# A change to a kernel

A Trainium2 kernel in raw Bass. Each change is traced through the code before it is run; then its result is given, and at the end why.

## The inputs

From the reference program:

~~~python
D_MODEL = 1024
BATCH = 1
SEQ = 1024
DEPTH = 2
CHUNK = 64
CONV_W = 4
EPS = 1e-6
F32 = jnp.float32
GDN_HEADS = 4
GDN_DK = 128
GDN_DV = 128
GDN_W = GDN_HEADS * GDN_DV
SSD_HEADS = 16
SSD_P = 64
SSD_N = 128
SSD_GROUPS = 2
SSD_W = SSD_HEADS * SSD_P
RET_HEADS = 4
RET_DK = 128
RET_DV = 128
RET_W = RET_HEADS * RET_DV
ROPE_BASE = 10000.0
MIX_W = GDN_W + SSD_W + RET_W
GDN_SIZES = [GDN_HEADS * GDN_DK, GDN_HEADS * GDN_DK, GDN_W, GDN_W, GDN_HEADS, GDN_HEADS]
SSD_SIZES = [SSD_W, SSD_GROUPS * SSD_N, SSD_GROUPS * SSD_N, SSD_W, SSD_HEADS]
RET_SIZES = [RET_HEADS * RET_DK, RET_HEADS * RET_DK, RET_W, RET_W]
IN_SIZES = GDN_SIZES + SSD_SIZES + RET_SIZES
N_IN = sum(IN_SIZES)
GDN_CONV_CH = 2 * GDN_HEADS * GDN_DK + GDN_W
SSD_CONV_CH = SSD_W + 2 * SSD_GROUPS * SSD_N
kernel_name = "hybrid_gdn_ssd_retention_parallel_groups"
_drawn_inputs = setup_inputs
def setup_inputs(seed: int = 0) -> dict:
    key = jax.random.key(seed)
    ks = jax.random.split(key, 16)
    nrm = jax.random.normal
    def inv_softplus_dt(k, shape):
        dt = jnp.exp(jax.random.uniform(k, shape, F32, np.log(1e-3), np.log(1e-1)))
        return dt + jnp.log(-jnp.expm1(-dt))
    return {
        "x": nrm(ks[0], (BATCH, SEQ, D_MODEL), F32),
        "pre_norm": 1.0 + 0.05 * nrm(ks[1], (DEPTH, D_MODEL), F32),
        "post_norm": 1.0 + 0.05 * nrm(ks[2], (DEPTH, D_MODEL), F32),
        "w_in": nrm(ks[3], (DEPTH, D_MODEL, N_IN), F32) * D_MODEL ** -0.5,
        "gdn_conv": nrm(ks[4], (DEPTH, CONV_W, GDN_CONV_CH), F32) * CONV_W ** -0.5,
        "gdn_A_log": jnp.log(jax.random.uniform(ks[5], (DEPTH, GDN_HEADS), F32, 1.0, 16.0)),
        "gdn_dt_bias": inv_softplus_dt(ks[6], (DEPTH, GDN_HEADS)),
        "gdn_norm": 1.0 + 0.05 * nrm(ks[7], (DEPTH, GDN_DV), F32),
        "ssd_conv": nrm(ks[8], (DEPTH, CONV_W, SSD_CONV_CH), F32) * CONV_W ** -0.5,
        "ssd_conv_b": 0.02 * nrm(ks[9], (DEPTH, SSD_CONV_CH), F32),
        "ssd_A_log": jnp.log(jax.random.uniform(ks[10], (DEPTH, SSD_HEADS), F32, 1.0, 16.0)),
        "ssd_dt_bias": inv_softplus_dt(ks[11], (DEPTH, SSD_HEADS)),
        "ssd_D": 1.0 + 0.1 * nrm(ks[12], (DEPTH, SSD_HEADS), F32),
        "ssd_norm": 1.0 + 0.05 * nrm(ks[13], (DEPTH, SSD_W), F32),
        "ret_norm": 1.0 + 0.05 * nrm(ks[14], (DEPTH, RET_DV), F32),
        "w_out": nrm(ks[15], (DEPTH, MIX_W, D_MODEL), F32) * MIX_W ** -0.5,
    }
def setup_inputs(seed=0):
    import zlib
    import numpy as np
    out = dict(_drawn_inputs(seed))
    spreads = {}
    factors = {'gdn_norm': 2.947, 'ret_norm': 3.054, 'ssd_conv_b': 3.076}
    for name, (base, spread) in spreads.items():
        noise = np.random.default_rng([zlib.crc32(name.encode()), seed]).standard_normal(out[name].shape)
        drawn = base * np.exp(spread * noise) if base else spread * noise
        out[name] = __import__('jax').numpy.asarray(drawn.astype(out[name].dtype))
    for name, factor in factors.items():
        out[name] = (out[name] * factor).astype(out[name].dtype)
    return out
~~~

## The kernel

This version passes the check below. Parts that the changes do not touch are left out, as marked.

~~~python
from contextlib import ExitStack
import numpy as np
import concourse.bass as bass
from concourse import mybir
ALU = mybir.AluOpType
ACT = mybir.ActivationFunctionType
F32 = mybir.dt.float32
P = 128
D, SEQ, DEPTH = 1024, 1024, 2
HALF = 512
NT = HALF // P
KD = D // P
PARTS = DEPTH * SEQ // HALF
EPS = 1e-6
GH, SH, RH = 4, 16, 4
SG, SP = 2, 64
HG = SH // SG
DK = 128
NDEC = GH + SH
NSM = GH + NDEC
LEVELS = 7
TAPS = 4
GROUPS = 4
PC = 256
N_GDN_PC, N_GZ, N_BC, N_SZ, N_SX, N_RET = 6, 2, 2, 2, 2, 8
PIECES = ([("gz", i) for i in range(N_GZ)] + [("gdn", i) for i in range(N_GDN_PC)] + [("bc", i) for i in range(N_BC)]
          + [(k, g, i) for g in range(SG) for k, n in (("sz", N_SZ), ("sx", N_SX)) for i in range(n)]
          + [("ret", i) for i in range(N_RET)])
AT = {piece: i for i, piece in enumerate(PIECES)}
W_RING = 3
SLOTS = 2
MIX_BANKS = (2, 3, 4, 5, 6)
LAM = [1.0 - 2.0 ** (-5.0 - h) for h in range(RH)]
C_ID, C_UP, C_LOW, C_ONE, C_LEV = 0, 128, 256, 384, 512
C_DM = C_LEV + LEVELS * 128
C_QD = C_DM + RH * 128
C_KD = C_QD + RH * 128
C_PW = C_KD + RH
C_ZERO = C_PW + 8
C_END = C_ZERO + 4
ROPE = NT * (DK // 2 + DK)
Q_CONV, Q_BIAS, Q_PRE, Q_MIX = 0, 96, 108, 116
Q_END = Q_MIX + 16
R_A, R_DT, R_D, R_END = 0, NDEC, 2 * NDEC, 2 * NDEC + SH
# ... lines 45 to 61 left out
    half = DK // 2
# ... lines 63 to 71 left out
def mixing_steps(p):
    out = [("gdn_decay", p, h) for h in range(GH)]
    for h in range(GH):
        out += [("gdn_turn", p, h), ("gdn_back", p, h), ("gdn_gram", p, h), ("gdn_x0", p, h)]
        for k in range(1, LEVELS):
            out += [("gdn_p", p, h, k), ("gdn_xx", p, h, k)]
        out.append(("gdn_w", p, h))
        for c in range(NT):
            out += [("gdn_v", p, h, c), ("gdn_o", p, h, c)]
        out.append(("gdn_fin", p, h))
    out.append(("mix_turn", p, 0))
    out.append(("bc_turn", p))
    for g in range(SG):
        out.append(("x_turn", p, g))
        out.append(("ssd_l", p, g, 0))
        for c in range(NT):
            out += [("ssd_l", p, g, c + 1)] * (c + 1 < NT) + [("ssd_y", p, g, c)]
        out.append(("mix_turn", p, 1 + g))
    for h in range(RH):
        out += [("ret_turn", p, h), ("ret_s", p, h)] + [("ret_o", p, h, c) for c in range(NT)] + [("ret_fin", p, h)]
    out.append(("mix_turn", p, 3))
    return out
def make_plan():
    mix = [s for p in range(PARTS) for s in mixing_steps(p)]
    plan, done, at = [], set(), [0]
    outs = []
    def emit(s):
        plan.append(s)
        done.add(s)
    def ready(s):
        kind, p = s[0], s[1]
        after = lambda i, half: ("proj", p, i + half, 1 - half, 3)
        need = {"gdn_turn": lambda: after(AT["gdn", (3 * s[2] + 2) // 2], (3 * s[2] + 2) % 2),
                "gdn_decay": lambda: ("small2", p), "gdn_fin": lambda: ("proj", p, AT["gz", N_GZ - 1], 1, 3),
                "bc_turn": lambda: after(AT["bc", N_BC - 1], 1),
                "x_turn": lambda: after(AT["sx", s[2], N_SX - 1], 1),
                "ret_turn": lambda: ("proj", p, AT["ret", 2 * s[2] + 1], 1, 3)}.get(kind)
        return need is None or need() in done
    def mix_one(between=True):
        s = mix[at[0]]
        if not ready(s):
            return False
        if s[0] == "mix_turn" and outs:
            if not between:
                return False
            flush_outs(len(outs))
        at[0] += 1
        emit(s)
        if s[0] == "mix_turn":
            outs.extend(("out", s[1], s[2], n, t) for n in range(2) for t in range(NT))
            if s[2] == GROUPS - 1:
                outs.extend(("final", s[1], t) for t in range(NT))
        return True
    def mix_until(s):
        while s not in done:
            assert mix_one(), (s, mix[at[0]])
    def flush_outs(n):
        while outs and n:
            emit(outs.pop(0))
            n -= 1
    for p in range(PARTS):
        if p >= 2:
            while ("final", p - 2, NT - 1) not in done:
                mix_until(("mix_turn", p - 2, 3))
                flush_outs(99)
        for t in range(NT):
            if ("scale", p, t) not in done:
                emit(("scale", p, t))
            if t:
                mix_one()
            emit(("norm", p, t))
        mix_one()
        emit(("small", p))
        mix_one()
        mix_one()
        emit(("small2", p))
        for i, piece in enumerate(PIECES):
            for half in range(2):
                for s in frees(p, i, half):
                    mix_until(s)
                flush_outs(2)
                if i == len(PIECES) - 1 and p + 1 < PARTS:
                    if p >= 1:
                        while ("final", p - 1, NT - 1) not in done:
                            mix_until(("mix_turn", p - 1, 3))
                            flush_outs(99)
                    emit(("scale", p + 1, half))
                for q in range(4):
                    emit(("proj", p, i, half, q))
                    mix_one(q == 3)
    while at[0] < len(mix):
        assert mix_one()
        flush_outs(2)
    flush_outs(99)
    return plan
def slot_of(p, i, half):
    kind = PIECES[i][0]
    if kind == "gdn":
        return 10 * p + (2 * PIECES[i][1] + half) // 3
    if kind == "sx":
        return 10 * p + 4 + PIECES[i][1]
    if kind == "ret":
        return 10 * p + 6 + PIECES[i][1] // 2
    return None
def slot_reader(n):
    p, j = divmod(n, 10)
    if j < 4:
        return ("gdn_turn", p, j)
    if j < 6:
        return ("x_turn", p, j - 4)
    return ("ret_o", p, j - 6, NT - 1)
def gate_of(p, i):
    kind = PIECES[i][0]
    return {"gz": 4 * p, "sz": 4 * p + 1 + (PIECES[i][1] if kind == "sz" else 0), "ret": 4 * p + 3}.get(kind)
def frees(p, i, half):
    need = []
    n = slot_of(p, i, half)
    if n is not None and n >= SLOTS:
        need.append(slot_reader(n - SLOTS))
    g = gate_of(p, i)
    if g is not None and g >= 2:
        need.append(("mix_turn", (g - 2) // 4, (g - 2) % 4))
    if PIECES[i][0] == "bc" and p:
        need.append(("ssd_y", p - 1, SG - 1, NT - 1))
    return need
def bank_uses(step):
# ... lines 198 to 216 left out
    if k == "mix_turn":
        return [("mix", (*step, t)) for t in range(NT)]
    if k == "bc_turn":
        return [("mix", (*step, j, g)) for g in range(SG) for j in range(2)]
    if k == "x_turn":
        return [("mix", (*step, c)) for c in range(NT)]
    if k == "ssd_l":
        return [("mix", (*step, j)) for j in range(2)]
    if k == "ssd_y":
        return [("mix", (*step, j)) for j in "yzw"]
    if k == "ret_turn":
        return [("mix", (*step, j)) for j in "qk"]
    if k == "ret_s":
        return [("mix", step)]
    if k == "ret_o":
        return ([("o", ("ret_oo", *step[1:3]))] if step[3] == 0 else []) + [("mix", step)]
    return []
def hybrid_kernel(nc, x, w_in, w_small, w_out, cons, rope, pars, rows, post_norm, out):
    plan = make_plan()
# ... lines 236 to 243 left out
    x1 = nc.dram_tensor("x_mid", (SEQ, D), F32, kind="Internal").ap()
    with ExitStack() as ctx:
        def sb(name, *shape):
            return ctx.enter_context(nc.sbuf_tensor(name, [P, *shape], F32))
        def sem(name):
            return ctx.enter_context(nc.semaphore(name))
        ps = ctx.enter_context(nc.psum_tensor("ps", [P, 8, 512], F32))
# ... lines 251 to 264 left out
        bc = sb("bc", 4, HALF)
        gate = sb("gate", 2, NT, 512)
# ... lines 267 to 269 left out
        st_s = sb("st_s", SG, 512)
        st_r = sb("st_r", RH, P)
        small = sb("small", 2, NT, NSM)
        beta = sb("beta", 2, NT, GH)
        dt = sb("dt", 2, NT, NDEC)
        dg = sb("dg", 2, NT, NDEC)
        dec = sb("dec", 2, 3, NT, NDEC)
        sm_t = sb("sm_t", 6, NT * NDEC)
        ss = sb("ss", 16)
        rs = sb("rs", 16)
        sc = sb("sc", 6, NT)
        gss = sb("gss", 8)
        xss = sb("xss", 4)
        xrs, ssr, frs = sb("xrs", 2), sb("ssr", 2), sb("frs", 2)
        xf = sb("xf", D)
        xfin = xf[:]
        wk = sb("wk", 12, NT, P)
        et = sb("et", GH, NT, P)
        vnew = sb("vnew", 2, P)
        junk = sb("junk", 2, 512)
        kh, kb, qh, qe, kbe, kdc, vb, kT, kbT, qT, qeT = (wk[:, i] for i in range(11))
        X, XT, PP, wT, bT0, bT1, aT, att = kh, kb, qh, qh, qe, kT, kbT, qT
        lg2 = sb("lg2", 1024)
        flat = wk[:, :, :, :].rearrange("p a c n -> p (a c n)")
        bt = flat[:, 0:1024].rearrange("p (g c n) -> p g c n", g=SG, c=NT)
        gT = flat[:, 1024:2048].rearrange("p (g c n) -> p g c n", g=SG, c=NT)
        xt = flat[:, 2048:4096].rearrange("p (c n) -> p c n", c=NT)
        aU = flat[:, 4096:5120]
        LGs = (flat[:, 5120:6144], lg2[:])
        xdt, xw, xD, yy = (et[:, i].rearrange("p c n -> p (c n)") for i in range(4))
# ... lines 300 to 306 left out
        wsm_in = sem("small_loaded")
        x_in = [sem(f"x_loaded{i}") for i in range(2)]
        xf_in = [sem(f"xf_loaded{i}") for i in range(2)]
        x_stored = sem("x_stored")
        rope_in, post_in = sem("rope_loaded"), sem("post_loaded")
        act_step, dve_step, pool_step = sem("act_step"), sem("dve_step"), sem("pool_step")
        names = ["nega_ready", "x_squares", "x_mean", "x_rstd", "x_normed", "sm_abs", "sm_exp", "sm_beta_exp", "sm_decays",
                 "conv_done", "silu_done", "gdn_squares", "gdn_sums", "gdn_rstd", "gdn_gu", "gdn_masks", "gdn_xt", "gdn_attn",
                 "gdn_used", "o_squares", "o_mean", "o_rstd", "o_mixed", "ssd_au", "ssd_lg", "ssd_xdt", "ssd_xw", "ssd_xd",
                 "ssd_state", "ssd_ygated", "ssd_squares", "ssd_mean", "ssd_rstd", "ssd_mixed", "ret_rot", "ret_sum", "ret_kd",
                 "gdn_state", "ret_state", "f_squares", "f_mean", "f_rstd", "f_scaled", "f_done", "mix_read", "gdn_done",
                 "states_clear", "bt_free"]
        S = {n: sem(n) for n in names}
        ident = con[:, C_ID:C_ID + P]
        upper = con[:, C_UP:C_UP + P]
        lower = con[:, C_LOW:C_LOW + P]
        ones = con[:, C_ONE:C_ONE + P]
        pw = con[:, C_PW:C_PW + 8]
        def bank(tag):
            return ps[:, bank_of[tag], :]
        def bank4(tag, n=NT):
            return bank(tag).rearrange("p (c n) -> p c n", c=n)
        def wait_filled(eng, tag):
            eng.wait_ge(filled[bank_of[tag]], use_of[tag] + 1)
        def wait_emptied(eng, tag):
            eng.wait_ge(emptied[bank_of[tag]], use_of[tag] + 1)
        def empty(ins, tag):
            ins.then_inc(emptied[bank_of[tag]], 1)
        def over_rows(a, n=NT):
            return a.unsqueeze(1).broadcast_to([P, n, a.shape[1]])
        def over_cols(a, m=P):
            return a.unsqueeze(2).broadcast_to([P, a.shape[1], m])
        def slot_view(n, h):
            return slot[:, n % SLOTS, :]
# ... lines 341 to 354 left out
        def piece_no(p, j):
            return order[("in", p, j)] if not isinstance(j, tuple) else order[("out", p, *j)]
# ... lines 357 to 373 left out
        def ssd_before(s):
            m = NT * (SG * s[1] + s[2]) + s[3] - 1
            return ("ssd_y", m // (NT * SG), m // NT % SG, m % NT)
        def slot_wait(eng, n):
            if n is None or n < SLOTS:
                return
            r = slot_reader(n - SLOTS)
            if r[0] == "gdn_turn":
                wait_filled(eng, (*r, "v"))
            elif r[0] == "x_turn":
                wait_filled(eng, (*r, NT - 1))
            else:
                wait_filled(eng, r)
        def gate_wait(eng, G):
            if G >= 2:
                wait_filled(eng, ("mix_turn", (G - 2) // 4, (G - 2) % 4, NT - 1))
        def x_rows(p, t):
            r = (p % 2) * HALF + t * P
            return (x if p < 2 else x1)[r:r + P, :]
        @block.sync
        def _(sp):
# ... lines 395 to 398 left out
            for s in plan:
                k, p = s[0], s[1]
                if k == "norm" and s[2] == 0:
                    if p:
                        wait_filled(sp, ("small", p - 1))
                    sp.dma_start(wsm[:], w_small[p // 2]).then_inc(wsm_in, 16)
                if k == "scale":
# ... lines 406 to 421 left out
        def loaded_piece(eng, n):
            eng.wait_ge(w_in_sem[n % W_RING], 16 * (n // W_RING + 1))
        @block.tensor
        def _(pe):
            last_use = {}
            def opened(tag):
                if use_of[tag]:
                    pe.wait_ge(emptied[bank_of[tag]], use_of[tag])
                return bank(tag)
            def close(ins, tag):
                ins.then_inc(filled[bank_of[tag]], 1)
            def mm(o, a, b, start=True, stop=True):
                return nc.tensor.matmul(o, a, b, start=start, stop=stop)
            def turn(o, a):
                return nc.tensor.transpose(o, a, ident)
            pe.wait_ge(loaded, 16 * (1 + 2 * DEPTH))
            for s in plan:
# ... lines 439 to 514 left out
                elif k == "gdn_back":
                    h = s[2]
                    wait_emptied(pe, ("gdn_turn", p, h, "k"))
                    for j, src in enumerate((kh, kb, qh, qe)):
                        if j == 2:
                            wait_emptied(pe, ("gdn_turn", p, h, "q"))
                        tag = (*s, j)
                        b = opened(tag)
# ... lines 523 to 525 left out
                elif k == "gdn_gram":
                    h = s[2]
                    for j, src in enumerate((kbT, qT)):
                        wait_emptied(pe, ("gdn_back", p, h, j + 1))
                        tag = (*s, j)
                        b = opened(tag)
# ... lines 532 to 541 left out
                elif k == "gdn_p":
                    h, lv = s[2], s[3]
                    wait_emptied(pe, ("gdn_x0", p, h) if lv == 1 else ("gdn_xx", p, h, lv - 1, 1))
                    pe.wait_ge(S["gdn_masks"], (LEVELS - 1) * (GH * p + h) + lv)
                    b = opened(s)
# ... lines 547 to 582 left out
                elif k == "gdn_o":
# ... lines 584 to 586 left out
                    if c == 0:
                        opened(oo)
                        wait_emptied(pe, ("gdn_back", p, h, 3))
                        pe.wait_ge(S["gdn_attn"], GH * p + h + 1)
                    o = bank(oo)[:, c * P:(c + 1) * P]
# ... lines 592 to 595 left out
                    if c == NT - 1:
                        close(i, oo)
                    b = opened(s)[:, 0:P]
                    close(mm(b, kdc[:, c, :], vnew[:, c % 2, :]), s)
                elif k == "mix_turn":
                    G = 4 * p + s[2]
                    if s[2] in (0, 3):
                        pe.wait_ge(S["o_mixed"], 8 * p + (4 if s[2] == 0 else 8))
                    else:
                        pe.wait_ge(S["ssd_mixed"], NT * (SG * p + s[2]))
                    for t in range(NT):
                        tag = (*s, t)
                        b = opened(tag)
                        for j in range(4):
                            i = turn(b[:, j * P:(j + 1) * P], gate[:, G % 2, t, j * P:(j + 1) * P])
                        close(i, tag)
                elif k == "bc_turn":
                    pe.wait_ge(S["silu_done"], 24 * p + 16)
                    for g in range(SG):
# ... lines 615 to 636 left out
                    m = NT * (SG * p + g) + c
                    pe.wait_ge(S["ssd_au"], m + 1)
                    for j in range(2):
                        tag = (*s, j)
                        close(mm(opened(tag), lower, aU[:, j * 512:(j + 1) * 512]), tag)
                elif k == "ssd_y":
                    g, c = s[2:]
                    m = NT * (SG * p + g) + c
                    first = p % 2 == 0 and c == 0
                    pe.wait_ge(S["ssd_lg"], m + 1)
                    LG = LGs[m % 2]
                    tag = (*s, "y")
                    b = opened(tag)
                    for j in range(HG):
                        i = mm(b[:, j * SP:(j + 1) * SP], LG[:, j * P:(j + 1) * P], xdt[:, j * SP:(j + 1) * SP])
                    close(i, tag)
                    tag = (*s, "z")
                    b = opened(tag)
                    if first:
                        pe.wait_ge(S["states_clear"], p // 2 + 1)
                    elif c or p % 2:
                        pe.wait_ge(S["ssd_state"], m if c else m - NT + 0)
                    close(mm(b, bc[:, 2 + g, c * P:(c + 1) * P], st_s[:, g, :]), tag)
                    tag = (*s, "w")
                    b = opened(tag)
                    pe.wait_ge(S["ssd_xw"], m + 1)
                    close(mm(b, bt[:, g, c, :], xw), tag)
                elif k == "ret_turn":
                    h = s[2]
                    pe.wait_ge(S["ret_rot"], 2 * (RH * p + h) + 2)
                    v = slot[:, (10 * p + 6 + h) % SLOTS, 0:1024].rearrange("p (t q n) -> p t q n", t=NT, q=2)
                    for j, name in enumerate("qk"):
# ... lines 669 to 673 left out
                elif k == "ret_s":
                    h = s[2]
                    wait_emptied(pe, ("ret_turn", p, h, "q"))
                    wait_emptied(pe, ("ret_turn", p, h, "k"))
                    b = opened(s)
                    for c in range(NT):
                        i = mm(b[:, c * P:(c + 1) * P], rkT[:, c, :], rqT[:, c, :])
                    close(i, s)
                elif k == "ret_o":
# ... lines 683 to 698 left out
                    if c == 0:
                        pe.wait_ge(S["ret_kd"], RH * p + h + 1)
                    b = opened(s)[:, 0:P]
                    close(mm(b, rkd[:, c, :], vv[:, c, :]), s)
        @block.vector
        def _(dve):
            n_step = [0]
            def chain(ins):
                n_step[0] += 1
                ins.then_inc(dve_step, 1)
                dve.wait_ge(dve_step, n_step[0])
            tt, ts, stt = nc.vector.tensor_tensor, nc.vector.tensor_scalar, nc.vector.scalar_tensor_tensor
            def clear_states():
                nc.vector.memset(st_s[:].rearrange("p a b -> p (a b)"), 0.0).then_inc(S["states_clear"], 1)
            def mean_eps(src, dst, width, name):
                ts(dst, src, 1.0 / width, EPS, ALU.mult, ALU.add).then_inc(S[name], 1)
            conv_at = None
# ... lines 716 to 720 left out
            for s in plan:
# ... lines 722 to 735 left out
                elif k == "small":
# ... lines 737 to 758 left out
                    chain(nc.vector.reciprocal(beta[:, p % 2], beta[:, p % 2]))
                    tt(dg[:, p % 2], dt[:, p % 2], over_rows(nega[:, l, :]), ALU.mult).then_inc(S["sm_decays"], 1)
                elif k == "proj":
                    i, half, q = s[2], s[3], s[4]
# ... lines 763 to 810 left out
                        dve.sem_inc(S["ret_rot"], 1)
                elif k == "gdn_turn":
# ... lines 813 to 821 left out
                    dve.wait_ge(S["gdn_rstd"], n + 1)
                    wait_emptied(dve, ("small2", p))
                    rq, rk = rs[:, 0:4], rs[:, 4:8]
                    nc.vector.tensor_copy(sc[:, 0, :], rk)
# ... lines 826 to 839 left out
                elif k == "gdn_gram":
# ... lines 841 to 852 left out
                    chain(tt(bT0, aT, over_rows(con[:, C_LEV:C_LEV + P]), ALU.mult))
                    stt(XT, bT0, -1.0, over_rows(ident), ALU.mult, ALU.add).then_inc(S["gdn_xt"], 1)
                elif k == "gdn_xx":
                    h, lv = s[2], s[3]
                    if lv < LEVELS - 1:
                        tag = (*s, 0)
                        wait_filled(dve, tag)
                        wait_emptied(dve, ("gdn_x0", p, h) if lv == 1 else ("gdn_xx", p, h, lv - 1, 1))
                        empty(tt(X, X, bank4(tag), ALU.subtract), tag)
                    tag = (*s, 1 if lv < LEVELS - 1 else 0)
# ... lines 863 to 879 left out
                elif k in ("gdn_fin", "ret_fin"):
# ... lines 881 to 883 left out
                    G = 4 * p + 3 * r
# ... lines 885 to 921 left out
                elif k == "ssd_y":
                    g, c = s[2:]
                    m = NT * (SG * p + g) + c
                    G = 4 * p + 1 + g
                    heads = slice(GH + HG * g, GH + HG * (g + 1))
                    per_head = lambda a: a.unsqueeze(2).broadcast_to([P, HG, SP])
                    v8 = lambda a: a.rearrange("p (h n) -> p h n", h=HG)
                    wait_emptied(dve, ("x_turn", p, g, c))
                    if m:
                        dve.wait_ge(S["ssd_xw"], m)
                        wait_filled(dve, (*ssd_before(s), "y"))
                    tt(v8(xdt), v8(xt[:, c, :]), per_head(dt[:, p % 2, c, heads]), ALU.mult).then_inc(S["ssd_xdt"], 1)
                    wait_emptied(dve, ("ssd_l", p, g, c, 1))
                    L3 = LGs[m % 2].rearrange("p (h n) -> p h n", h=HG)
                    if c == 0:
                        wait_emptied(dve, ("bc_turn", p, 1, g))
                    tt(L3, L3, over_rows(gT[:, g, c, :], HG), ALU.mult).then_inc(S["ssd_lg"], 1)
                    tag = (*s, "z")
                    wait_filled(dve, tag)
                    if m:
                        dve.wait_ge(S["ssd_mixed"], m)
                    empty(tt(v8(yy), v8(bank(tag)), per_head(dec[:, p % 2, 0, c, heads]), ALU.mult), tag)
                    wait_emptied(dve, tag)
                    tag = (*s, "y")
                    empty(tt(yy, yy, bank(tag), ALU.add), tag)
                    tag = (*s, "w")
                    st = st_s[:, g, :]
                    wait_filled(dve, tag)
                    chain(tt(v8(st), v8(st), per_head(dec[:, p % 2, 2, c, heads]), ALU.mult))
                    empty(tt(st, st, bank(tag), ALU.add), tag)
                    wait_emptied(dve, tag)
                    if first_half is False and c == NT - 1 and g == SG - 1 and l + 1 < DEPTH:
                        clear_states()
                    dve.sem_inc(S["ssd_state"], 1)
                    dve.wait_ge(S["ssd_xd"], m + 1)
                    chain(tt(yy, yy, xD, ALU.add))
                    wait_emptied(dve, ("proj", p, AT["sz", g, N_SZ - 1], 1))
                    tt(yy, yy, gate[:, G % 2, c, :], ALU.mult).then_inc(S["ssd_ygated"], 1)
                    dve.wait_ge(S["ssd_squares"], m + 1)
                    mean_eps(ss[:, 6:7], ss[:, 7:8], 512, "ssd_mean")
                elif k == "ret_turn":
                    h = s[2]
                    tag = (*s, "q")
                    wait_filled(dve, tag)
                    nc.vector.tensor_copy(rqT, bank4(tag))
                    empty(tt(rqd, bank4(tag), over_rows(con[:, C_QD + h * P:C_QD + (h + 1) * P]), ALU.mult), tag)
                elif k == "ret_s":
                    h = s[2]
                    wait_filled(dve, s)
# ... lines 971 to 991 left out
        def _(act):
            A = nc.scalar.activation
            n_step = [0]
            def chain(ins):
                n_step[0] += 1
                ins.then_inc(act_step, 1)
                act.wait_ge(act_step, n_step[0])
            silu_at = None
            junk_read = []
            def square_into_junk(read_by):
                if junk_read:
                    act.wait_ge(*junk_read.pop())
                junk_read.append(read_by)
            act.wait_ge(loaded, 16 * (1 + 2 * DEPTH))
            A(nega[:], row[:, :, R_A:R_A + NDEC], ACT.Exp).then_inc(S["nega_ready"], 1)
            for s in plan:
                k, p = s[0], s[1]
                l, first_half = p // 2, p % 2 == 0
                if k == "scale":
# ... lines 1011 to 1014 left out
                    for j in range(2):
                        ins = A(junk[:, j, :], xin[:, n % 2, j * 512:(j + 1) * 512], ACT.Square, accum_out=xss[:, j:j + 1])
                    ins.then_inc(S["x_squares"], 1)
                    act.wait_ge(S["x_rstd"], n + 1)
                    A(xin[:, n % 2, :], xin[:, n % 2, :], ACT.Copy, scale=xrs[:, 0:1]).then_inc(S["x_normed"], 1)
                elif k == "small":
                    act.wait_ge(S["sm_abs"], p + 1)
                    A(sm_t[:, 1, :], sm_t[:, 5, :], ACT.Exp, scale=-1.0).then_inc(S["sm_exp"], 1)
                    A(beta[:, p % 2], small[:, p % 2, :, 0:GH], ACT.Exp, scale=-1.0).then_inc(S["sm_beta_exp"], 1)
                elif k == "small2":
                    wait_filled(act, s)
                    empty(A(dec[:, p % 2].rearrange("p j t n -> p (j t n)"), bank(s)[:, 0:3 * NT * NDEC], ACT.Exp), s)
                elif k == "proj" and s[4] == 3:
# ... lines 1028 to 1039 left out
                    if mt:
# ... lines 1041 to 1044 left out
                        if first_half:
                            act.wait_ge(act_step, n_step[0]) if n_step[0] else None
                            A(halo[:, m, :], bank(tag)[:, HALF - 3:HALF], ACT.Copy)
                        empty(A(raw[:, n % 2, 3:3 + HALF], bank(tag), ACT.Copy), tag)
                        silu_at = (n, m, dst, slot_of(p, i, half))
                    elif kind in ("gz", "sz"):
                        j = PIECES[i][-1]
                        G = gate_of(p, i)
# ... lines 1053 to 1055 left out
                    elif PIECES[i][1] % 2:
                        h = PIECES[i][1] // 2
                        G = gate_of(p, i)
# ... lines 1059 to 1067 left out
                elif k == "gdn_turn":
# ... lines 1069 to 1071 left out
                    for j, name in enumerate("qk"):
                        tag = (*s, name)
                        wait_filled(act, tag)
                        ins = A(junk[:, j, :], bank(tag), ACT.Square)
                    ins.then_inc(S["gdn_squares"], 1)
                elif k == "gdn_back":
                    for j, o in enumerate((kT, kbT, qT, qeT)):
# ... lines 1079 to 1090 left out
                elif k in ("gdn_fin", "ret_fin"):
# ... lines 1092 to 1095 left out
                    square_into_junk((S["o_mean"], n + 1))
                    A(junk[:, 0, :], bank(oo), ACT.Square).then_inc(S["o_squares"], 1)
                elif k == "bc_turn":
                    if p:
# ... lines 1100 to 1106 left out
                elif k == "x_turn":
                    g = s[2]
                    if SG * p + g:
                        act.wait_ge(S["ssd_xd"], NT * (SG * p + g))
                        act.wait_ge(S["ssd_xdt"], NT * (SG * p + g))
                    for c in range(NT):
                        tag = (*s, c)
                        wait_filled(act, tag)
                        empty(A(xt[:, c, :], bank(tag), ACT.Copy), tag)
                elif k == "ssd_l":
                    g, c = s[2:]
                    m = NT * (SG * p + g) + c
                    LG = LGs[m % 2]
                    if m >= 2:
                        wait_filled(act, (*ssd_before(ssd_before(s)), "y"))
                    for j in range(2):
                        tag = (*s, j)
                        wait_filled(act, tag)
                        empty(A(LG[:, j * 512:(j + 1) * 512], bank(tag), ACT.Exp), tag)
                elif k == "ssd_y":
                    g, c = s[2:]
                    m = NT * (SG * p + g) + c
                    G = 4 * p + 1 + g
                    act.wait_ge(S["ssd_ygated"], m + 1)
                    square_into_junk((S["ssd_mean"], m + 1))
                    A(junk[:, 0, :], yy, ACT.Square, accum_out=ss[:, 6:7]).then_inc(S["ssd_squares"], 1)
                    act.wait_ge(S["ssd_rstd"], m + 1)
                    A(gate[:, G % 2, c, :], yy, ACT.Copy, scale=ssr[:, 0:1]).then_inc(S["ssd_mixed"], 1)
                elif k == "ret_turn":
                    h = s[2]
                    tag = (*s, "k")
                    wait_filled(act, tag)
                    empty(A(rkT, bank4(tag), ACT.Copy), tag)
                    v = slot[:, (10 * p + 6 + h) % SLOTS, 0:1024].rearrange("p (t q n) -> p t q n", t=NT, q=2)
                    if h:
                        wait_filled(act, ("ret_o", p, h - 1, NT - 1))
                    else:
                        act.wait_ge(S["ssd_mixed"], NT * SG * (p + 1))
                    A(rkd, v[:, :, 1, :], ACT.Copy, scale=con[:, C_KD + h:C_KD + h + 1]).then_inc(S["ret_kd"], 1)
                elif k == "final":
                    t = s[2]
                    n = NT * p + t
                    wait_emptied(act, ("out", p, GROUPS - 1, 1, t))
                    if n:
                        act.wait_ge(S["f_mean"], n)
                    square_into_junk((S["f_mean"], n + 1))
                    A(junk[:].rearrange("p a b -> p (a b)"), acc[:, t, :], ACT.Square, accum_out=ss[:, 8:9]).then_inc(S["f_squares"], 1)
                    act.wait_ge(S["f_rstd"], n + 1)
                    A(acc[:, t, :], acc[:, t, :], ACT.Copy, scale=frs[:, 0:1]).then_inc(S["f_scaled"], 1)
        @block.gpsimd
        def _(pool):
            tt, ts = nc.gpsimd.tensor_tensor, nc.gpsimd.tensor_scalar
            n_step = [0]
            def chain(ins):
                n_step[0] += 1
                ins.then_inc(pool_step, 1)
                pool.wait_ge(pool_step, n_step[0])
            pool.wait_ge(loaded, 16 * (1 + 2 * DEPTH))
            for s in plan:
                k, p = s[0], s[1]
                if k == "scale":
                    n = NT * p + s[2]
                    pool.wait_ge(S["x_mean"], n + 1)
                    if n:
                        pool.wait_ge(S["x_normed"], n)
                    tt(xrs[:, 0:1], xss[:, 2:3], pw[:, 0:1], ALU.pow).then_inc(S["x_rstd"], 1)
                elif k == "gdn_decay":
                    h = s[2]
                    if h == 0:
                        pool.wait_ge(S["sm_decays"], p + 1)
                        if p:
                            pool.wait_ge(S["ret_sum"], 2 * RH * p)
                        pool.dma_start(rp[:], rope[p % 2]).then_inc(rope_in, 16)
                    if h >= 2:
# ... lines 1181 to 1183 left out
                elif k == "gdn_turn":
                    n = GH * p + s[2]
                    pool.wait_ge(S["gdn_sums"], n + 1)
                    if n:
                        wait_emptied(pool, ("gdn_turn", (n - 1) // GH, (n - 1) % GH, "q"))
                    chain(ts(gss[:, :], gss[:, :], EPS, None, ALU.add))
                    tt(rs[:, 0:8], gss[:, :], pw, ALU.pow).then_inc(S["gdn_rstd"], 1)
                elif k == "gdn_gram":
                    h = s[2]
                    for lv in range(1, LEVELS):
                        if lv == 2:
                            pool.wait_ge(S["gdn_xt"], GH * p + h + 1)
                        if lv == 1:
                            wait_emptied(pool, (*s, 1))
                            tt(att, att, over_rows(upper), ALU.mult).then_inc(S["gdn_attn"], 1)
                        if lv >= 3:
                            wait_filled(pool, ("gdn_p", p, h, lv - 2))
                        m = con[:, C_LEV + lv * P:C_LEV + (lv + 1) * P]
                        tt((bT0, bT1)[lv % 2], aT, over_rows(m), ALU.mult).then_inc(S["gdn_masks"], 1)
                elif k in ("gdn_fin", "ret_fin"):
                    n = 8 * p + 4 * (k == "ret_fin") + s[2]
                    pool.wait_ge(S["o_mean"], n + 1)
                    if n:
                        pool.wait_ge(S["o_mixed"], n)
                    tt(rs[:, 12:16], rs[:, 8:12], pw[:, 0:4], ALU.pow).then_inc(S["o_rstd"], 1)
                elif k == "ssd_l":
                    g, c = s[2:]
                    m = NT * (SG * p + g) + c
                    heads = slice(GH + HG * g, GH + HG * (g + 1))
                    if m:
                        wait_filled(pool, ("ssd_l", *ssd_before(s)[1:], 1))
                    if g == 0 and c == 0:
                        pool.wait_ge(S["o_mixed"], 8 * p + 4)
                    tt(aU.rearrange("p (h n) -> p h n", h=HG), over_rows(upper, HG), over_cols(dg[:, p % 2, c, heads]),
                       ALU.mult).then_inc(S["ssd_au"], 1)
                elif k == "ssd_y":
# ... lines 1220 to 1223 left out
                    v8 = lambda a: a.rearrange("p (h n) -> p h n", h=HG)
                    pool.wait_ge(S["ssd_xdt"], m + 1)
                    if m:
                        wait_filled(pool, (*ssd_before(s), "w"))
                    tt(v8(xw), v8(xdt), per_head(dec[:, p % 2, 1, c, heads]), ALU.mult).then_inc(S["ssd_xw"], 1)
                    if m:
                        pool.wait_ge(S["ssd_ygated"], m)
                    tt(v8(xD), v8(xt[:, c, :]), per_head(row[:, p // 2, R_D + HG * g:R_D + HG * (g + 1)]), ALU.mult)\
                        .then_inc(S["ssd_xd"], 1)
                    pool.wait_ge(S["ssd_mean"], m + 1)
                    if m:
                        pool.wait_ge(S["ssd_mixed"], m)
                    tt(ssr[:, 0:1], ss[:, 7:8], pw[:, 0:1], ALU.pow).then_inc(S["ssd_rstd"], 1)
                elif k == "final":
                    t = s[2]
                    n = NT * p + t
                    if n:
                        pool.wait_ge(S["f_done"], n)
                    if n % (2 * NT) == 0:
                        pool.dma_start(post[:], post_norm[p // 2].partition_broadcast(P)).then_inc(post_in, 16)
                    pool.dma_start(xfin, x_rows(p, t)).then_inc(xf_in[0], 16)
                    pool.wait_ge(S["f_mean"], n + 1)
                    tt(frs[:, 0:1], ss[:, 9:10], pw[:, 0:1], ALU.pow).then_inc(S["f_rstd"], 1)
                    pool.wait_ge(S["f_done"], n + 1)
                    r = (p % 2) * HALF + t * P
                    pool.dma_start((x1 if p < 2 else out)[r:r + P, :], acc[:, t, :]).then_inc(x_stored, 16)
            pool.wait_ge(x_stored, 16 * NT * PARTS)
def kernel(**inputs):
# ... lines 1252 to 1255 left out
    at = np.cumsum([0, 512, 512, 512, 512, 4, 4, 1024, 256, 256, 1024, 16, 512, 512, 512, 512])
# ... lines 1257 to 1287 left out
    args = [nc.dram_tensor(k, v.shape, mybir.dt.from_np(v.dtype), kind="ExternalInput").ap() for k, v in arrays.items()]
    out = nc.dram_tensor("out_0", (SEQ, D), F32, kind="ExternalOutput").ap()
# ... lines 1290 to 1293 left out
~~~

## The check

Each version is built for the chip and then run in the instruction-level simulator with its race detector on. The run must end, and the outputs must be finite and agree with the reference within bounds. A version can fail by a data race, a semaphore race, a deadlock, NaN or inf, wrong values, a read of memory that it has not written, or a refusal by the build. The simulator fills memory that was never written with NaN and refuses most reads of bytes that still belong to an earlier tile.

## Change 1, to the kernel above

~~~diff
--- before.py
+++ after.py
@@ -86,6 +86,7 @@
         out.append(("ssd_l", p, g, 0))
         for c in range(NT):
             out += [("ssd_l", p, g, c + 1)] * (c + 1 < NT) + [("ssd_y", p, g, c)]
+        out.append(("ssd_norm", p, g))
         out.append(("mix_turn", p, 1 + g))
     for h in range(RH):
         out += [("ret_turn", p, h), ("ret_s", p, h)] + [("ret_o", p, h, c) for c in range(NT)] + [("ret_fin", p, h)]
@@ -93,7 +94,8 @@
     return out
 def make_plan():
     mix = [s for p in range(PARTS) for s in mixing_steps(p)]
-    plan, done, at = [], set(), [0]
+    plan, done, at, rest = [], set(), [0], [0]
+    pause = {"gdn_turn": 4, "gdn_back": 1, "gdn_gram": 2, "gdn_fin": 1, "ret_turn": 1, "ret_fin": 1, "ssd_norm": 2, "x_turn": 1}
     outs = []
     def emit(s):
         plan.append(s)
@@ -107,9 +109,12 @@
                 "x_turn": lambda: after(AT["sx", s[2], N_SX - 1], 1),
                 "ret_turn": lambda: ("proj", p, AT["ret", 2 * s[2] + 1], 1, 3)}.get(kind)
         return need is None or need() in done
-    def mix_one(between=True):
+    def mix_one(between=True, forced=False):
         s = mix[at[0]]
         if not ready(s):
+            return False
+        if rest[0] > 0 and not forced:
+            rest[0] -= 1
             return False
         if s[0] == "mix_turn" and outs:
             if not between:
@@ -117,6 +122,7 @@
             flush_outs(len(outs))
         at[0] += 1
         emit(s)
+        rest[0] = pause.get(s[0], 0)
         if s[0] == "mix_turn":
             outs.extend(("out", s[1], s[2], n, t) for n in range(2) for t in range(NT))
             if s[2] == GROUPS - 1:
@@ -124,7 +130,7 @@
         return True
     def mix_until(s):
         while s not in done:
-            assert mix_one(), (s, mix[at[0]])
+            assert mix_one(True, True), (s, mix[at[0]])
     def flush_outs(n):
         while outs and n:
             emit(outs.pop(0))
@@ -137,14 +143,11 @@
         for t in range(NT):
             if ("scale", p, t) not in done:
                 emit(("scale", p, t))
-            if t:
-                mix_one()
             emit(("norm", p, t))
-        mix_one()
-        emit(("small", p))
-        mix_one()
-        mix_one()
-        emit(("small2", p))
+            if t + 2 < NT:
+                emit(("scale", p, t + 2))
+            mix_one()
+            flush_outs(2)
         for i, piece in enumerate(PIECES):
             for half in range(2):
                 for s in frees(p, i, half):
@@ -159,8 +162,12 @@
                 for q in range(4):
                     emit(("proj", p, i, half, q))
                     mix_one(q == 3)
+                if (i, half) == (0, 0):
+                    emit(("small", p))
+                if (i, half) == (1, 0):
+                    emit(("small2", p))
     while at[0] < len(mix):
-        assert mix_one()
+        assert mix_one(True, True)
         flush_outs(2)
     flush_outs(99)
     return plan
@@ -223,7 +230,7 @@
     if k == "ssd_l":
         return [("mix", (*step, j)) for j in range(2)]
     if k == "ssd_y":
-        return [("mix", (*step, j)) for j in "yzw"]
+        return [("mix", (*step, j)) for j in "zyw"]
     if k == "ret_turn":
         return [("mix", (*step, j)) for j in "qk"]
     if k == "ret_s":
@@ -280,7 +287,7 @@
         sc = sb("sc", 6, NT)
         gss = sb("gss", 8)
         xss = sb("xss", 4)
-        xrs, ssr, frs = sb("xrs", 2), sb("ssr", 2), sb("frs", 2)
+        xrs, ssr, frs, sss = sb("xrs", 2), sb("ssr", NT), sb("frs", 2), sb("sss", 2 * NT)
         xf = sb("xf", D)
         xfin = xf[:]
         wk = sb("wk", 12, NT, P)
@@ -313,7 +320,7 @@
         names = ["nega_ready", "x_squares", "x_mean", "x_rstd", "x_normed", "sm_abs", "sm_exp", "sm_beta_exp", "sm_decays",
                  "conv_done", "silu_done", "gdn_squares", "gdn_sums", "gdn_rstd", "gdn_gu", "gdn_masks", "gdn_xt", "gdn_attn",
                  "gdn_used", "o_squares", "o_mean", "o_rstd", "o_mixed", "ssd_au", "ssd_lg", "ssd_xdt", "ssd_xw", "ssd_xd",
-                 "ssd_state", "ssd_ygated", "ssd_squares", "ssd_mean", "ssd_rstd", "ssd_mixed", "ret_rot", "ret_sum", "ret_kd",
+                 "ssd_state", "ssd_ygated", "ssd_squares", "ssd_chunk_squares", "ssd_mean", "ssd_rstd", "ssd_mixed", "ret_rot", "ret_sum", "ret_kd",
                  "gdn_state", "ret_state", "f_squares", "f_mean", "f_rstd", "f_scaled", "f_done", "mix_read", "gdn_done",
                  "states_clear", "bt_free"]
         S = {n: sem(n) for n in names}
@@ -602,7 +609,7 @@
                     if s[2] in (0, 3):
                         pe.wait_ge(S["o_mixed"], 8 * p + (4 if s[2] == 0 else 8))
                     else:
-                        pe.wait_ge(S["ssd_mixed"], NT * (SG * p + s[2]))
+                        pe.wait_ge(S["ssd_mixed"], SG * p + s[2])
                     for t in range(NT):
                         tag = (*s, t)
                         b = opened(tag)
@@ -643,20 +650,21 @@
                     g, c = s[2:]
                     m = NT * (SG * p + g) + c
                     first = p % 2 == 0 and c == 0
+                    tag = (*s, "z")
+                    b = opened(tag)
+                    if first:
+                        pe.wait_ge(S["states_clear"], p // 2 + 1)
+                    elif c or p % 2:
+                        pe.wait_ge(S["ssd_state"], m if c else m - NT)
+                    close(mm(b, bc[:, 2 + g, c * P:(c + 1) * P], st_s[:, g, :]), tag)
                     pe.wait_ge(S["ssd_lg"], m + 1)
+                    pe.wait_ge(S["ssd_xdt"], m + 1)
                     LG = LGs[m % 2]
                     tag = (*s, "y")
                     b = opened(tag)
                     for j in range(HG):
                         i = mm(b[:, j * SP:(j + 1) * SP], LG[:, j * P:(j + 1) * P], xdt[:, j * SP:(j + 1) * SP])
                     close(i, tag)
-                    tag = (*s, "z")
-                    b = opened(tag)
-                    if first:
-                        pe.wait_ge(S["states_clear"], p // 2 + 1)
-                    elif c or p % 2:
-                        pe.wait_ge(S["ssd_state"], m if c else m - NT + 0)
-                    close(mm(b, bc[:, 2 + g, c * P:(c + 1) * P], st_s[:, g, :]), tag)
                     tag = (*s, "w")
                     b = opened(tag)
                     pe.wait_ge(S["ssd_xw"], m + 1)
@@ -931,15 +939,10 @@
                         dve.wait_ge(S["ssd_xw"], m)
                         wait_filled(dve, (*ssd_before(s), "y"))
                     tt(v8(xdt), v8(xt[:, c, :]), per_head(dt[:, p % 2, c, heads]), ALU.mult).then_inc(S["ssd_xdt"], 1)
-                    wait_emptied(dve, ("ssd_l", p, g, c, 1))
-                    L3 = LGs[m % 2].rearrange("p (h n) -> p h n", h=HG)
-                    if c == 0:
-                        wait_emptied(dve, ("bc_turn", p, 1, g))
-                    tt(L3, L3, over_rows(gT[:, g, c, :], HG), ALU.mult).then_inc(S["ssd_lg"], 1)
                     tag = (*s, "z")
                     wait_filled(dve, tag)
                     if m:
-                        dve.wait_ge(S["ssd_mixed"], m)
+                        dve.wait_ge(S["ssd_ygated"], m)
                     empty(tt(v8(yy), v8(bank(tag)), per_head(dec[:, p % 2, 0, c, heads]), ALU.mult), tag)
                     wait_emptied(dve, tag)
                     tag = (*s, "y")
@@ -956,9 +959,18 @@
                     dve.wait_ge(S["ssd_xd"], m + 1)
                     chain(tt(yy, yy, xD, ALU.add))
                     wait_emptied(dve, ("proj", p, AT["sz", g, N_SZ - 1], 1))
-                    tt(yy, yy, gate[:, G % 2, c, :], ALU.mult).then_inc(S["ssd_ygated"], 1)
-                    dve.wait_ge(S["ssd_squares"], m + 1)
-                    mean_eps(ss[:, 6:7], ss[:, 7:8], 512, "ssd_mean")
+                    tt(gate[:, G % 2, c, :], yy, gate[:, G % 2, c, :], ALU.mult).then_inc(S["ssd_ygated"], 1)
+                elif k == "ssd_norm":
+                    dve.wait_ge(S["ssd_squares"], SG * p + s[2] + 1)
+                    mean_eps(sss[:, 0:NT], sss[:, NT:2 * NT], 512, "ssd_mean")
+                elif k == "ssd_l":
+                    g, c = s[2:]
+                    m = NT * (SG * p + g) + c
+                    wait_emptied(dve, ("ssd_l", p, g, c, 1))
+                    if c == 0:
+                        wait_emptied(dve, ("bc_turn", p, 1, g))
+                    L3 = LGs[m % 2].rearrange("p (h n) -> p h n", h=HG)
+                    tt(L3, L3, over_rows(gT[:, g, c, :], HG), ALU.mult).then_inc(S["ssd_lg"], 1)
                 elif k == "ret_turn":
                     h = s[2]
                     tag = (*s, "q")
@@ -1123,15 +1135,20 @@
                         tag = (*s, j)
                         wait_filled(act, tag)
                         empty(A(LG[:, j * 512:(j + 1) * 512], bank(tag), ACT.Exp), tag)
-                elif k == "ssd_y":
-                    g, c = s[2:]
-                    m = NT * (SG * p + g) + c
-                    G = 4 * p + 1 + g
-                    act.wait_ge(S["ssd_ygated"], m + 1)
-                    square_into_junk((S["ssd_mean"], m + 1))
-                    A(junk[:, 0, :], yy, ACT.Square, accum_out=ss[:, 6:7]).then_inc(S["ssd_squares"], 1)
-                    act.wait_ge(S["ssd_rstd"], m + 1)
-                    A(gate[:, G % 2, c, :], yy, ACT.Copy, scale=ssr[:, 0:1]).then_inc(S["ssd_mixed"], 1)
+                elif k == "ssd_norm":
+                    n = SG * p + s[2]
+                    G = 4 * p + 1 + s[2]
+                    if n:
+                        act.wait_ge(S["ssd_mean"], n)
+                    for c in range(NT):
+                        act.wait_ge(S["ssd_ygated"], NT * n + c + 1)
+                        square_into_junk((S["ssd_chunk_squares"], (NT - 1) * n + c + 1) if c < NT - 1 else (S["ssd_squares"], n + 1))
+                        A(junk[:, 0, :], gate[:, G % 2, c, :], ACT.Square, accum_out=sss[:, c:c + 1])\
+                            .then_inc(S["ssd_chunk_squares" if c < NT - 1 else "ssd_squares"], 1)
+                    act.wait_ge(S["ssd_rstd"], n + 1)
+                    for c in range(NT):
+                        ins = A(gate[:, G % 2, c, :], gate[:, G % 2, c, :], ACT.Copy, scale=ssr[:, c:c + 1])
+                    ins.then_inc(S["ssd_mixed"], 1)
                 elif k == "ret_turn":
                     h = s[2]
                     tag = (*s, "k")
@@ -1141,7 +1158,7 @@
                     if h:
                         wait_filled(act, ("ret_o", p, h - 1, NT - 1))
                     else:
-                        act.wait_ge(S["ssd_mixed"], NT * SG * (p + 1))
+                        act.wait_ge(S["ssd_mixed"], SG * (p + 1))
                     A(rkd, v[:, :, 1, :], ACT.Copy, scale=con[:, C_KD + h:C_KD + h + 1]).then_inc(S["ret_kd"], 1)
                 elif k == "final":
                     t = s[2]
@@ -1230,10 +1247,12 @@
                         pool.wait_ge(S["ssd_ygated"], m)
                     tt(v8(xD), v8(xt[:, c, :]), per_head(row[:, p // 2, R_D + HG * g:R_D + HG * (g + 1)]), ALU.mult)\
                         .then_inc(S["ssd_xd"], 1)
-                    pool.wait_ge(S["ssd_mean"], m + 1)
-                    if m:
-                        pool.wait_ge(S["ssd_mixed"], m)
-                    tt(ssr[:, 0:1], ss[:, 7:8], pw[:, 0:1], ALU.pow).then_inc(S["ssd_rstd"], 1)
+                elif k == "ssd_norm":
+                    n = SG * p + s[2]
+                    pool.wait_ge(S["ssd_mean"], n + 1)
+                    if n:
+                        pool.wait_ge(S["ssd_mixed"], n)
+                    tt(ssr[:], sss[:, NT:2 * NT], pw[:, 0:NT], ALU.pow).then_inc(S["ssd_rstd"], 1)
                 elif k == "final":
                     t = s[2]
                     n = NT * p + t
~~~

### Trace

**Step 1. Hunks in order.**
- `mixing_steps`: a new step `("ssd_norm", p, g)` before `mix_turn` 1+g.
- `make_plan`: `rest`/`pause` make `mix_one` skip some calls, and `forced` overrides that.
- Plan head: `scale(p, t + 2)` is emitted after `norm(p, t)`, with `flush_outs(2)`. `small` and `small2` move after the projections of pieces 0 and 1.
- `bank_uses`: `ssd_y` order becomes z, y, w.
- `sb`: `ssr` has 4 columns, and a new `sss` has 8. New semaphore `ssd_chunk_squares`.
- PE: `mix_turn` counts `ssd_mixed` per group. `ssd_y` runs z first and adds a wait on `ssd_xdt`.
- DVE: the LG multiply moves to `ssd_l`, the gated product goes into `gate`, and the mean moves to `ssd_norm`.
- ACT: four squares and four scalings in `ssd_norm`; the `ret_kd` wait is recounted.
- Pool: `ssd_rstd` moves to `ssd_norm`, over 4 columns.

**Step 2. ssd_norm counts.** ACT runs once per (p, g), with `n = SG * p + s[2]`. Chunk squares give 3 increments per n, and `(NT - 1) * n + c + 1` names 1, 2, 3 for n=0 and 4, 5, 6 for n=1. `ssd_squares` and `ssd_mixed` reach n+1. PE at `mix_turn` with s[2]=1, p=0 waits for 1, and with s[2]=2 for 2. At p=3, s[2]=2 it waits for 8, the total of 4·2. `ret_turn` waits for `SG * (p + 1)`: 2 at p=0, 8 at p=3. The counts agree.

**Step 3. Buffers of ssd_norm.** Who writes `sss` before DVE reads it? ACT's `accum_out` fills columns 0..3, and `dve.wait_ge(S["ssd_squares"], ...)` covers the last of them; the Trainium skill's PSUM page calls the ScalarE queue strict FIFO. Reuse by ACT waits for `ssd_mean` n. DVE's overwrite of columns 4..7 follows `ssd_squares` n+1, which ACT issues after it waited for `ssd_rstd` n, so Pool had read them. Pool's `ssr` write waits for `ssd_mixed` n. All operands are SBUF, legal for Pool. No fault in these buffers.

**Step 4. z, y, w on PE.** z reads `bc[:, 2 + g]`, which `bc_turn` already waited for with `silu_done` 24p+16. It reads `st_s` after `ssd_state` m, or `m - NT` for c=0 in an odd part. For p=1, g=0, m=8 that is 4, reached by g=0, c=3 of part 0. y needs LG from the moved multiply (`ssd_lg` m+1) and `xdt`, whose old implied order is replaced by the new `ssd_xdt` wait. The declared bank order zyw equals the order of the `opened` calls.

**Step 5. Moved LG multiply.** DVE order in a group is l0, l1, y0, l2, y1, l3, y2, y3. At l2, ACT waits for y of m=0, and PE's y0 needs `ssd_lg` 1 (DVE at l0) and `ssd_xdt` 1 (DVE at y0), both ahead of DVE's l2. No cycle forms there. The wait on `bc_turn` for `gT` moves with the multiply.

**Step 6. gate.** DVE overwrites `gate[:, G % 2, c, :]` after `wait_emptied(... AT["sz", g, N_SZ - 1], 1)`, so the gate values exist. ACT squares after `ssd_ygated` `NT * n + c + 1`. `yy` is now DVE only, guarded by `ssd_ygated` m. This closes.

**Step 7. small and small2.** They follow pieces 0 and 1, both gz. `gdn_decay` of p is not ready until `small2`, and `mix_one` returns False for it. Could `mix_until` assert on it? `frees` for gz at p names `mix_turn(p - 1, 2)`, and gdn's first demand inside p is `gdn_turn(p, 0)` at slot 10p+2, well past piece 1. No assertion there.

**Step 8. The scale order, by hand.** For p ≥ 1, the last piece of p-1 emits `("scale", p, half)` for half 0 and 1, so scales 0 and 1 precede the loop, and t=0 and t=1 add 2 and 3: order 0, 1, 2, 3. What of p=0, where no earlier part exists?
- t=0: scale(0,0) is not done, so it is emitted; then norm(0,0); then `t + 2 < NT` holds and scale(0,2) is emitted.
- t=1: `("scale", 0, 1) not in done`, so scale(0,1) is emitted; then norm(0,1); then scale(0,3).
- t=2, t=3: both scales are done; norm(0,2), norm(0,3).

The order is 0, 2, 1, 3. Every engine walks this same plan.

**Step 9. Do the counts tolerate that order?** Pool at `scale` uses `n = NT * p + s[2]`, an index and not a running count. First trip, n=0: it waits for `x_mean` 1, then raises `x_rstd` to 1. Second trip is scale(0,2), n=2: `pool.wait_ge(S["x_mean"], 3)` and then `pool.wait_ge(S["x_normed"], 2)`.

ACT's first trip raises `x_normed` to 1. Its second trip, n=2, raises `x_squares` to 2 and then meets `act.wait_ge(S["x_rstd"], n + 1)`, which is 3. `x_rstd` stands at 1, and only Pool's scale step raises it.

Pool needs `x_normed` at least 2, which only ACT's copy after that wait can supply. ACT needs `x_rstd` 3, which needs two more Pool instructions. Each holds the other; scale(0,1), which would give the missing counts, lies behind scale(0,2) in both streams.

**Step 10. Can an unseen line release it?** The DVE part of `scale` (x_mean) and the DMA loads are left out. They do not matter: even with `x_mean` satisfied, the `x_normed` 2 against `x_rstd` 3 cycle stands wholly in printed lines. PE and the rest then starve for `x_normed` data.

**Step 11. Weighing.** The later places close by their waits. The cycle occurs in the first few instructions of part 0, on every schedule, before any SSD work is reached. A wrong value or race further on would not be met first. The forecast is that ACT and Pool wait on each other at the second scale step and the run never ends.

Verdict before the run: it deadlocks (chance of passing: 3 in 100).

### Result

The version deadlocked.

~~~text
DeadlockException: Deadlock detected!
simulate(): machine quiescent with 50 timeline(s) still parked — deadlock:
  core 0 I-10004: parked on SemWait { wait: SyncWait { sync_type: semaphore, id: 133, ant_name: Some("x_squares"), wait_mode: sem_ge_imm, wait_value: Some(3), wait_reg: None }, receive_overhead_ns: 7 }
  core 0 I-14822: parked on SemWait { wait: SyncWait { sync_type: semaphore, id: 135, ant_name: Some("x_rstd"), wait_mode: sem_ge_imm, wait_value: Some(3), wait_reg: None }, receive_overhead_ns: 8 }
  core 0 I-17075: parked on SemWait { wait: SyncWait { sync_type: semaphore, id: 134, ant_name: Some("x_mean"), wait_mode: sem_ge_imm, wait_value: Some(3), wait_reg: None }, receive_overhead_ns: 8 }
[cut]
~~~

## Trying a fix

Steps 8 and 9 found it: in the cut message `x_rstd` 3 is ACT's park, `x_mean` 3 Pool's, `x_squares` 3 likely DVE's. Scales 0 and 1 must come first. Additionally, z-first order leaves DVE's read of bank "y" without `wait_filled`; that needs its own wait.

~~~diff
--- before.py
+++ after.py
@@ -141,7 +141,8 @@
                 mix_until(("mix_turn", p - 2, 3))
                 flush_outs(99)
-        for t in range(NT):
+        for t in range(2):
             if ("scale", p, t) not in done:
                 emit(("scale", p, t))
+        for t in range(NT):
             emit(("norm", p, t))
             if t + 2 < NT:
@@ -947,4 +948,5 @@
                     wait_emptied(dve, tag)
                     tag = (*s, "y")
+                    wait_filled(dve, tag)
                     empty(tt(yy, yy, bank(tag), ALU.add), tag)
                     tag = (*s, "w")
~~~

Part 0 now takes scales 0, 1, 2, 3 like the later parts, so each indexed count is reached. The added wait orders DVE's add after the y matmuls; PE's y needs only `ssd_lg` and `ssd_xdt`, both raised earlier by DVE, so no cycle arises. The risk lies in left-out waits that leaned on the old order of y and z or of `small`, and in the two `ssd_lg` counts now raised close together. Chance of passing: 77 in 100.

The patched version passed the check.

The run confirms the two edits together; neither was tested alone, and the patched version was not run on a chip. They cure the deadlock and the open read, give up no part of the change, and keep the early scales and z before y. The forecast's "PE's y needs only" is false: `b = opened(tag)` can also wait for the bank to be emptied. Giving `x_squares` to DVE was a guess at left-out lines.

## Why change 1 failed

The code decides the case: `scale` steps wait on index-based counts, `n = NT * p + s[2]`, while each step raises a count by one, so scales must be emitted in index order. The starting kernel emitted scales as t rose, so its counts matched.

The second rule is that a wait on one fill covers no write that the filling engine makes after it. In the starting kernel PE closed y before z, so DVE's wait on z covered both banks. With z first, DVE's read of y needs a wait on y's fill, or on a fill that PE closes after it.

A chip would hang on the scale order too: the Trainium skill's page on debugging hangs lists an unsatisfiable set of semaphore waits as a cause.

The trace in hindsight. The forecast was right. Step 8 decided it with the order 0, 2, 1, 3, and step 9 gave the counts: `x_squares` 2, `x_rstd` 1 against 3. The result shows Pool parked at `x_mean` 3, the earlier of the two Pool waits quoted, so the `x_normed` wait was not reached. Step 10 set aside DVE's left-out lines; the printed cycle holds without them.

Step 7 is false in "They follow pieces 0 and 1": the code emits them after half 0 of each. Step 1 has the same fault in "move after the projections of pieces 0 and 1".

Step 11 is false in "The later places close by their waits": PE now fills z before y, and DVE's `empty(tt(yy, yy, bank(tag), ALU.add), tag)` for y follows only a filled wait on z. The deadlock hid that open read in the first run, and the patched version closes it before any run reached it.

To carry over. When a plan generator's emission order changes, list the first part's steps by hand, where nothing was emitted ahead, and compare their order with waits computed from step indices. When two fills change places, look for a reader that waits on only one of them.
